# A change to a kernel

A Trainium2 kernel in raw Bass. Each change is traced through the code before it is run; then its result is given, and at the end why.

## The inputs

From the reference program:

~~~python
D_MODEL = 1024
BATCH = 1
SEQ = 2048
DEPTH = 1
DEC_BATCH = 1
DEC_SEQ = 64
PAST_LEN = 128
CHUNK = 64
ATTN_HEADS = 4
ATTN_HEAD_DIM = D_MODEL // 16
D_ATTN_QK = ATTN_HEADS * 2 * ATTN_HEAD_DIM
D_ATTN = ATTN_HEADS * 2 * ATTN_HEAD_DIM
REC_HEADS = 4
REC_KEY_DIM = D_MODEL // 8
REC_VAL_DIM = D_MODEL // 8
D_REC_K = REC_HEADS * REC_KEY_DIM
D_REC = REC_HEADS * REC_VAL_DIM
D_MIX = D_ATTN + D_REC
SPLIT_SIZES = (D_ATTN_QK, D_ATTN_QK, D_ATTN, D_ATTN, D_REC_K, D_REC_K, D_REC, D_REC)
PROJ_WIDTH = 2 * D_ATTN_QK + 2 * D_ATTN + 2 * D_REC_K + 2 * D_REC
Q_BLOCK = 128
EPS = 1e-6
ATTN_SCALE = ATTN_HEAD_DIM ** -0.5
kernel_name = 'hybrid_diffattn_hgrn2_streaming'
_drawn_inputs = setup_inputs
def setup_inputs(seed: int = 0) -> dict:
    key = jax.random.key(seed)
    ks = jax.random.split(key, 13)
    nrm = jax.random.normal
    f32 = jnp.float32
    return {
        'x_prompt': nrm(ks[0], (BATCH, SEQ, D_MODEL), f32),
        'x_sample': nrm(ks[1], (DEC_BATCH, DEC_SEQ, D_MODEL), f32),
        'cache_k': nrm(ks[2], (DEPTH, DEC_BATCH, PAST_LEN, ATTN_HEADS, 2 * ATTN_HEAD_DIM), f32),
        'cache_v': nrm(ks[3], (DEPTH, DEC_BATCH, PAST_LEN, ATTN_HEADS, 2 * ATTN_HEAD_DIM), f32),
        'state_h': 0.5 * nrm(ks[4], (DEPTH, DEC_BATCH, REC_HEADS, REC_KEY_DIM, REC_VAL_DIM), f32),
        'norm_g': 1.0 + 0.02 * nrm(ks[5], (DEPTH, D_MODEL), f32),
        'w_in': nrm(ks[6], (DEPTH, D_MODEL, PROJ_WIDTH), f32) * D_MODEL ** -0.5,
        'lambda_qk': 0.1 * nrm(ks[7], (DEPTH, 4, ATTN_HEAD_DIM), f32),
        'subln_g': 1.0 + 0.02 * nrm(ks[8], (DEPTH, 2 * ATTN_HEAD_DIM), f32),
        'rec_lb': 0.1 * nrm(ks[9], (DEPTH + 1, D_REC_K), f32),
        'rec_norm_g': 1.0 + 0.02 * nrm(ks[10], (DEPTH, REC_VAL_DIM), f32),
        'w_out': nrm(ks[11], (DEPTH, D_MIX, D_MODEL), f32) * D_MIX ** -0.5,
        'final_g': 1.0 + 0.02 * nrm(ks[12], (D_MODEL,), f32),
    }
def setup_inputs(seed=0):
    import zlib
    import numpy as np
    out = dict(_drawn_inputs(seed))
    spreads = {}
    factors = {}
    for name, (base, spread) in spreads.items():
        noise = np.random.default_rng([zlib.crc32(name.encode()), seed]).standard_normal(out[name].shape)
        drawn = base * np.exp(spread * noise) if base else spread * noise
        out[name] = jnp.asarray(drawn.astype(out[name].dtype))
    for name, factor in factors.items():
        out[name] = (out[name] * factor).astype(out[name].dtype)
    return out
~~~

## The kernel

This version passes the check below. Parts that the changes do not touch are left out, as marked.

~~~python
from contextlib import ExitStack
import numpy as np
import concourse.bass as bass
from concourse import mybir
P = 128
D_MODEL = 1024
SEQ = 2048
DEC = 64
PAST = 128
HEADS = 4
HD = 64
VD = 128
CHUNK = 64
KT = D_MODEL // P
PT = SEQ // P
NT = PT + 1
SAMPLE = NT - 1
# ... lines 18 to 29 left out
    return t if t < PT else CACHE_SLOT + 1
def keys_of(t):
    if t < PT:
        return 0, P * (t + 1)
    return CACHE_SLOT * P, PAST + DEC
def chunks_of(t):
    k0, n = keys_of(t)
    return [(k0 + c, min(512, n - c), c) for c in range(0, n, 512)]
def blocks_of(t, c):
    k0, w, _ = chunks_of(t)[c]
    return [(b, (k0 + b) // P, min(P, w - b)) for b in range(0, w, P)]
def slot3(t):
    return 2 if t == SAMPLE else t % 2
def lo_of(b, kt):
    before = 0 if b else 1
    if kt in LO_POOL:
        return "w_lo_pool", before * len(LO_POOL) + LO_POOL.index(kt) + 1
    return "w_lo_vec", before * (KT - len(LO_POOL)) + kt + 1 - sum(j < kt for j in LO_POOL)
def hi_of(b, kt):
    return (0 if b else KT) + kt + 1
NCH = sum(len(chunks_of(t)) for t in range(NT))
# ... lines 51 to 57 stand in the diff
def build(nc, x_prompt, x_sample, cache_k, cache_v, state_h, norm_g, w_in, lambda_qk, subln_g, rec_lb,
          rec_norm_g, w_out, final_g, y_prompt, y_sample, new_k_prompt, new_v_prompt, new_h_prompt,
          new_k_sample, new_v_sample, new_h_sample):
    f32, f32r, i32 = mybir.dt.float32, mybir.dt.float32r, mybir.dt.int32
    ALU, ACT, AX = mybir.AluOpType, mybir.ActivationFunctionType, mybir.AxisListType
    ctx = ExitStack()
    with ctx:
        def sb(name, shape, dt=f32):
            return ctx.enter_context(nc.sbuf_tensor(name, shape, dt))
        def ps(name):
            return ctx.enter_context(nc.psum_tensor(name, [P, 2, 512], f32))
        xs = nc.dram_tensor("xs", [NT, P, 2 * KT * P], f32).ap()
# ... lines 70 to 76 stand in the diff
        scores = sb("scores", [P, 2, SEQ])
        bias = sb("bias", [P, SEQ])
        at = sb("at", [P, 2, 512])
        qn = sb("qn", [P, 4, P])
        q2 = sb("q2", [P, 2, 2, P], f32r)
        kn = sb("kn", [P, 2, P])
        zz = sb("zz", [P, 2, P])
        ez = sb("ez", [P, 2, P])
        gate = sb("gate", [P, 3, 2, P])
        fb = sb("fb", [P, 3, P])
        rc = sb("rc", [P, 3, P])
        nb = sb("nb", [P, P])
        vr = sb("vr", [P, 3, P])
        lf = sb("lf", [P, P])
        qt = sb("qt", [P, P])
        kt_ = sb("kt_", [P, P])
        dd = sb("dd", [P, NX, P])
        xx = sb("xx", [P, NX, P])
        total = sb("total", [P, 3])
        kq = sb("kq", [P, 2, NS, P])
        kl, ql = kq[:, 0], kq[:, 1]
        masked = sb("masked", [P, NS - 1, P])
        causal = sb("causal", [P, NS - 1, P])
        st = sb("st", [P, P])
        kd = sb("kd", [P, P])
        state = sb("state", [P, P])
        state_s = sb("state_s", [P, P])
        mx = sb("mx", [P, 2, 2, P])
        junk = sb("junk", [P, 2 * P])
        junk_rows = (bias[:, D_MODEL:2 * D_MODEL],
                     dd[:, 0:8, :].rearrange("p a c -> p (a c)"))
        x_raw = (w_raw[:, 0, :], w_raw[:, 3, :])
        x_norm, x_gain = w_raw[:, 1, :], w_raw[:, 2, :]
        w_raw0 = ([scores[:, m, 1024 * a:1024 * a + 1024] for m in range(2) for a in range(2)]
                  + [vv[:, 8 * a:8 * a + 8, :].rearrange("p k c -> p (k c)") for a in range(2)]
                  + [bias[:, 1024 * a:1024 * a + 1024] for a in range(2)])
# ... lines 113 to 119 stand in the diff
        xn = vv[:, 0:2 * KT, :].rearrange("p (a k) c -> p a (k c)", a=2)
        kc = sb("kc", [P, 2, P])
        ident = sb("ident", [P, P])
        ones = sb("ones", [P, P])
        gains2 = sb("gains2", [P, 2, P])
        tables = (at[:, :, :].rearrange("p a c -> p (a c)").bitcast(i32), scores[:, 1, 1024:2048].bitcast(i32))
        lamv = masked[:, 0:2, :].rearrange("p a (b d) -> p (a b) d", b=2)
        lbr = sb("lbr", [P, 2, HEADS])
        lbw = sb("lbw", [P, 4, HEADS])
        lb = sb("lb", [P, HEADS])
        oml = sb("oml", [P, HEADS])
        lbh = sb("lbh", [P, 2])
        lam = sb("lam", [P, 6])
        half = sb("half", [P, 2])
        ssq = sb("ssq", [P, 2])
        ms = sb("ms", [P, 2])
        rs = sb("rs", [P, 2])
        tsq = sb("tsq", [P, 2])
        tms = sb("tms", [P, 2])
        trs = sb("trs", [P, 2])
        rsa = sb("rsa", [P, 1])
# ... lines 141 to 149 left out
        PER = dict(
            w_hi_ready=2 * KT, w_freed=2 * (KT - 1), proj_b=NT, proj_done=NT, a_evac=NT, b_evac=NT, qk_nat=NT, qk_hi=NT + 1,
# ... lines 152 to 166 left out
        S = {name: ctx.enter_context(nc.semaphore(name)) for name in list(PER) + [
            "x_in0", "x_in1", "gains_in", "const_in", *(f"raw_in{b}{kt}" for b in range(2) for kt in range(KT)), "xs_out0",
# ... lines 169 to 172 left out
            "apart", "f0_t", "f0_hi", "f0_lo", "fo_t", "fo_hi", "fo_lo", "fo_mm", "fo_add", "fo_sq", "fo_rs", "fo_y"]}
        def need(eng, h, name, n):
            eng.wait_ge(S[name], h * PER[name] + (PRIME.get(name, 0) + n))
        def apart(eng):
            eng.sem_inc(S["apart"], 1)
# ... lines 178 to 212 left out
        def _(sp):
            def raw_load(weights, b, kt):
                place = raw_piece(weights, b, kt)
                if weights is None:
                    sp.dma_start(place, w_out[0, kt * P:(kt + 1) * P, 512 * b:512 * b + 512]
                                 ).then_inc(S[f"raw_in{b}{kt}"], 16)
                else:
                    rows = w_in[0, kt * P:(kt + 1) * P, :].rearrange("p (g h c) -> p g h c", g=8, h=HEADS)
                    sp.dma_start(place.rearrange("p (g c) -> p g c", g=4),
                                 rows[:, 4 * b:4 * b + 4, bass.ds(weights, 1), :].rearrange("p g o c -> p g (o c)")
                                 ).then_inc(S[f"raw_in{b}{kt}"], 16)
# ... lines 224 to 241 left out
            for kt in range(2):
                raw_load(0, 1, kt)
            rows_load(1)
            for kt in range(2, KT):
                raw_load(0, 1, kt)
            for kt in range(KT):
                raw_load(0, 0, kt)
# ... lines 249 to 257 left out
            def mix_store(h, t):
                need(sp, h, "fin_done", t + 1)
                apart(sp)
                sp.dma_start(mix[t, :, :, bass.ds(h, 1), :].rearrange("p b o c -> p b (o c)"),
                             mx[:, t % 2, :, :]).then_inc(S[f"mix_out{t % 2}"], 16)
                if t == PT - 1:
                    sp.dma_start(new_h_prompt[0, 0, bass.ds(h, 1)].rearrange("o d v -> (o d) v"), state[:, :]
                                 ).then_inc(S["h_out"], 16)
            def sample_store(h):
                mix_store(h, SAMPLE)
                sp.dma_start(new_h_sample[0, 0, bass.ds(h, 1)].rearrange("o d v -> (o d) v"), state_s[:, :]
                             ).then_inc(S["hs_out"], 16)
            def load_heads(i, par):
                if not (isinstance(i, int) and i == 0):
                    sp.wait_ge(S["fo_t"], 2 * i + (par - 1))
                    apart(sp)
                sp.dma_start(heads_in[:, par, :],
                             mix[bass.ds(2 * i + par, 1)].rearrange("o p b h c -> (o p) (b h c)")
                             ).then_inc(S[f"mixin{par}"], 16)
            def head(h, last):
                def one_head(ap):
# ... lines 279 to 295 stand in the diff
                        sp.wait_ge(S[f"xs_out{t}"], 16 * XR_PER[t])
                    need(sp, h, "proj_done", done)
                    apart(sp)
                    x_load(t)
                for t in range(NT):
                    if first:
                        if t + 2 < NT:
                            rows_load(t + 2)
                        if t == 0:
                            xs_store(0)
                        if t < NT - 1:
                            xs_store(t + 1)
                    elif 1 <= t and t + 2 < NT:
                        need(sp, h, "proj_done", t)
                        apart(sp)
                        x_load(t + 2)
                    if t == 3:
                        if first:
                            need(sp, h, "proj_done", 1)
                        else:
                            need(sp, h - 1, "pv_done", NT)
                            apart(sp)
                            sp.wait_ge(S["hs_out"], 16 * h)
                            apart(sp)
                            need(sp, h - 1, "qk_t", NT + 1)
                        for d in range(2):
                            sp.dma_start(kc[:, :, HD * d:HD * d + HD],
                                         one_head(cache_k[0, 0]).rearrange("t (m e) -> t m e", m=2)
                                         ).then_inc(S["cache_in"], 16)
                        sp.dma_start(vv[:, CACHE_SLOT, :], one_head(cache_v[0, 0])).then_inc(S["cache_in"], 16)
                        sp.dma_start(state_s[:, :], state_h[0, 0, bass.ds(h, 1)].rearrange("o d v -> (o d) v")
                                     ).then_inc(S["cache_in"], 16)
                    if t == (SAMPLE - 1 if first else 2):
# ... lines 329 to 335 stand in the diff
                        need(sp, h, "proj_done", SAMPLE)
                        need(sp, h, "mix_out0", 16 * (EVEN - 1))
# ... lines 338 to 346 stand in the diff
                    r0, n = (t * P, P) if t < PT else (0, DEC)
                    sp.dma_start(one_head(ko[0, 0, r0:r0 + n]), kn[0:n, t % 2, :]).then_inc(S[f"k_out{t % 2}"], 16)
                    sp.dma_start(one_head(vo[0, 0, r0:r0 + n]), vv[0:n, slot_of(t), :]).then_inc(S["v_out"], 16)
# ... lines 350 to 357 stand in the diff
                        sample_store(h - 1)
            head(0, False)
            for h in range(1, HEADS - 1):
                head(h, False)
            head(HEADS - 1, True)
            def load_rows(i, par):
                sp.dma_start(rows_in[:, par, :], flat(x_rows[bass.ds(2 * i + par, 1)])
                             ).then_inc(S[f"rowsin{par}"], 16)
            def epi_store(i, par):
                sp.wait_ge(S["fo_y"], 2 * i + (par + 1))
                apart(sp)
                sp.dma_start(flat(y_rows[bass.ds(2 * i + par, 1)]), xn[:, par, :]).then_inc(S[f"y_out{par}"], 16)
            need(sp, HEADS - 1, "mix_out1", 16 * ODD)
            load_heads(1, 0)
            need(sp, HEADS - 1, "at_t", NCH - 1)
            for par in range(2):
                load_rows(0, par)
            need(sp, HEADS - 1, "neg_max", NT)
            sp.dma_start(gains[:, :], final_g.rearrange("(o d) -> o d", o=1).to_broadcast([P, D_MODEL])
                         ).then_inc(S["gains_in"], 16)
            load_heads(1, 1)
# ... lines 379 to 396 left out
            apart(sp)
            past(sp, "y_out1", 16 * ODD)
            apart(sp)
            need(sp, HEADS - 1, "k_out0", 16 * EVEN)
            apart(sp)
            need(sp, HEADS - 1, "k_out1", 16 * ODD)
            apart(sp)
            need(sp, HEADS - 1, "v_out", 16 * NT)
            apart(sp)
            need(sp, HEADS - 1, "h_out", 16)
            apart(sp)
            sp.wait_ge(S["hs_out"], 16 * HEADS)
            apart(sp)
        @block.tensor
        def _(pe):
# ... lines 412 to 414 left out
            def x_transposes(t):
# ... lines 416 to 420 left out
                for kt in range(KT):
# ... lines 422 to 425 left out
            def project(h, t, first):
                before = (h, t - 1) if t > 0 else None if first else (h - 1, SAMPLE)
# ... lines 428 to 430 left out
                if first:
# ... lines 432 to 435 left out
                steps = [(b, kt) for b in (1, 0) for kt in range(KT)]
                for b, kt in steps:
                    if kt == 0:
                        need(pe, h, ("a_evac", "pb_free")[b], t)
                    if b == 0 and kt == 6:
                        transpose_recurrence(h, t, first)
# ... lines 442 to 445 left out
                    if t == 0:
                        name, n = lo_of(b, kt)
                        need(pe, h, "w_hi_ready", hi_of(b, kt))
                        need(pe, h, name, n)
                    for part in range(2):
                        x = xr[:, slot, part, kt, :]
                        for w in ((w_hi, w_lo) if part == 0 else (w_hi,)):
                            last = mm(pab[:, b, :], x, w[:, kt, 512 * b:512 * b + 512],
                                      start=(kt == 0 and part == 0 and w is w_hi),
                                      stop=(kt == KT - 1 and part == 1))
                    if t == SAMPLE and kt < KT - 1:
                        last.then_inc(S["w_freed"], 1)
                    if b == 1 and kt >= 1:
                        if first and kt == (2 if t > 0 else KT - 1) and t < NT - 1:
# ... lines 460 to 462 left out
                    if b == 0 and kt == 0:
                        for c, m in units[KT - after:]:
                            qk(*before, c, m)
                    if kt == KT - 1:
                        last.then_inc(S[("proj_done", "proj_b")[b]], 1)
            def rec_scores(h, t):
# ... lines 469 to 479 left out
                apart(pe)
# ... lines 481 to 493 left out
            def attend(h, t, first, following):
# ... lines 495 to 500 left out
                if first and t + 2 < NT:
                    pe.wait_ge(S["x_lo"], t + 3)
                def transposes(c):
                    u = at_use(h, t, c)
                    need(pe, h, "t_evac", u - 1)
                    apart(pe)
                    need(pe, h, "combined", at_index[t, c] + 1)
                    apart(pe)
# ... lines 509 to 521 left out
                for c in range(len(chunks)):
# ... lines 523 to 526 left out
                    if c == len(chunks) - 1 and following:
                        transpose_qk(*following)
# ... lines 529 to 532 left out
            def transpose_recurrence(h, t, first):
                if first and t + 1 < NT:
# ... lines 535 to 567 left out
            def head(h, first):
                for t in range(NT):
                    project(h, t, first)
                    before = (h, t - 1) if t > 0 else None if first else (h - 1, SAMPLE)
                    if before:
                        attend(*before, first, (h, t))
# ... lines 574 to 585 left out
            def first_project():
                pe.wait_ge(S["fo_lo"], 1)
                need(pe, HEADS - 1, "a_evac", NT)
                for b, kt in [(b, kt) for b in (1, 0) for kt in range(KT)]:
# ... lines 590 to 593 left out
                    name, n = lo_of(b, kt)
                    need(pe, HEADS, "w_hi_ready", hi_of(b, kt))
                    need(pe, HEADS, name, n)
                    for part in range(2):
                        for w in ((w_hi, w_lo) if part == 0 else (w_hi,)):
                            last = mm(pab[:, b, :], xr[:, 0, part, kt, :], w[:, kt, 512 * b:512 * b + 512],
                                      start=(kt == 0 and part == 0 and w is w_hi),
                                      stop=(kt == KT - 1 and part == 1))
# ... lines 602 to 604 left out
            def epi_transposes(i, par):
# ... lines 606 to 608 left out
                for kt in range(KT):
# ... lines 610 to 612 left out
            def epi_project(i, par):
# ... lines 614 to 616 left out
                for kt in range(KT):
                    for part in range(2):
                        x = xr[:, par, part, kt, :]
                        for w in ((w_hi, w_lo) if part == 0 else (w_hi,)):
                            for b in range(2):
                                last = mm(bank[:, b, :], x, w[:, kt, 512 * b:512 * b + 512],
                                          start=(kt == 0 and part == 0 and w is w_hi),
                                          stop=(kt == KT - 1 and part == 1))
# ... lines 625 to 642 left out
        def _(act):
# ... lines 644 to 656 left out
            def split_weights(h, b, pieces):
                first = isinstance(h, int) and h < 0
                for kt in pieces:
                    if not first:
                        if kt < KT - 1:
                            need(act, h, "w_freed", (0 if b else KT - 1) + kt + 1)
                        else:
                            need(act, h, ("proj_done", "proj_b")[b], NT)
                    act.wait_ge(S[f"raw_in{b}{kt}"], (h + 1) * 16 + 16)
                    F(w_hi[:, kt, 512 * b:512 * b + 512], raw_piece(h + 1, b, kt), ACT.Copy
                      ).then_inc(S["w_hi_ready"], 1)
            x_square(0)
            split_weights(-1, 1, range(1))
            x_high(0)
            split_weights(-1, 1, range(1, 4))
            x_square(1)
            split_weights(-1, 1, range(4, KT))
            split_weights(-1, 0, range(KT))
# ... lines 675 to 741 left out
                  ).then_inc(S["qk_hi"], 1)
                if t == SAMPLE:
                    u = t_use["cache", t]
                    need(act, h, "qk_t", NT + 1)
                    s0 = CACHE_SLOT * P
                    F(kp[:, :, s0:s0 + P], tb[:, u % 2, 0:2 * P].rearrange("p (m c) -> p m c", m=2), ACT.Copy
                      ).then_inc(S["qk_hi"], 1)
            def softmax_exp(h, t):
                n = keys_of(t)[1]
                need(act, h, "neg_max", t + 1)
                for m in range(2):
                    last = F(scores[:, m, 0:n], scores[:, m, 0:n], ACT.Exp, bias=nmx[:, m:m + 1], scale=SCALE,
                             accum_out=sums[:, m:m + 1])
                last.then_inc(S["prob_ready"], 1)
            def decay_exp(h, t):
                need(act, h, "dist_ready", t + 1)
                if t > 0 or not (isinstance(h, int) and h == 0):
                    need(act, h, "k_decayed", t)
                    need(act, h, "q_decayed", t)
                F(xx[:, :, :], dd[:, :, :], ACT.Exp).then_inc(S["decay_ready"], 1)
            def head(h, first):
# ... lines 763 to 791 stand in the diff
                        copy_weights(*before, range(2, chunks))
                    copy_qk(h, t)
                    if before:
                        sum_squares(*before)
# ... lines 796 to 802 stand in the diff
                act.wait_ge(S[("f0_t", "fo_t")[part]], 1)
                F(xr[:, 0, 0, 4 * part:4 * part + 4, :].rearrange("p k c -> p (k c)"), pab[:, 1, :], ACT.Copy
                  ).then_inc(S[("f0_hi", "fo_hi")[part]], 1)
            def epi_hi(i, par):
                act.wait_ge(S["fo_t"], 2 * i + (par + 1))
                past(act, "fo_mm", 2 * i + (par - 1))
                F(xr[:, par, 0], tb[:, :, :], ACT.Copy).then_inc(S["fo_hi"], 1)
            def epi_square(i, par):
                past(act, "fo_add", 2 * i + (par + 1))
                F(junk_rows[par], rows_in[:, par, :], ACT.Square,
                  accum_out=tsq[:, par:par + 1]).then_inc(S["fo_sq"], 1)
            assert len(chunks_of(SAMPLE - 1)) == 4 and KT == 8
            head(0, True)
            for h in range(1, HEADS):
                head(h, False)
            softmax_exp(HEADS - 1, SAMPLE)
            epi_hi(0, 1)
            copy_decayed_keys(HEADS - 1, SAMPLE)
            copy_weights(HEADS - 1, SAMPLE, (0,))
            sum_squares(HEADS - 1, SAMPLE)
            epi_square(0, 0)
# ... lines 824 to 832 left out
        def _(dve):
# ... lines 834 to 838 left out
                setup[0] += 1
                ins.then_inc(S["vec_setup"], 1)
                dve.wait_ge(S["vec_setup"], setup[0])
            def x_normalise(t):
                dve.wait_ge(S["x_rs"], t + 1)
                stt(x_norm, x_raw[t % 2], trs[:, 0:1], x_gain, ALU.mult, ALU.mult).then_inc(S["x_rows"], 1)
            def x_low(t):
                dve.wait_ge(S["x_hi"], t + 1)
                tt(xr[:, t % XRING, 1].rearrange("p k c -> p (k c)"), tb[:, :, :].rearrange("p b c -> p (b c)"),
                   xr[:, t % XRING, 0].rearrange("p k c -> p (k c)").bitcast(f32), ALU.subtract
                   ).then_inc(S["x_lo"], 1)
            def split_weights(h, b, pieces):
                for kt in pieces:
                    need(dve, h + 1, "w_hi_ready", hi_of(b, kt))
                    half_ = slice(512 * b, 512 * b + 512)
                    tt(w_lo[:, kt, half_], raw_piece(h + 1, b, kt), w_hi[:, kt, half_].bitcast(f32), ALU.subtract
                       ).then_inc(S["w_lo_vec"], 1)
            v.memset(ones[:, :], 1.0)
            dve.wait_ge(S["gains_in"], 16)
            x_normalise(0)
            split_weights(-1, 1, (0,))
# ... lines 860 to 867 stand in the diff
                                       scalar=0.0, op0=ALU.mult, op1=ALU.add, accum_out=lam[:, j:j + 1]
                                       ).then_inc(S["lam_dots"], 1)
            setup_link(tt(lb[:, :], lbr[:, 0, :], lbr[:, 1, :], ALU.max))
            for r in range(2):
                tt(lbw[:, r, :], lbr[:, r, :], lb[:, :], ALU.subtract).then_inc(S["lb_shifted"], 1)
            dve.wait_ge(S["setup_exp"], 2)
            setup_link(tt(lam[:, 4:5], lam[:, 3:4], lam[:, 2:3], ALU.subtract))
            setup_link(v.tensor_scalar_add(lam[:, 5:6], lam[:, 4:5], -LAM_INIT))
            setup_link(tt(lb[:, :], lbw[:, 2, :], lbw[:, 3, :], ALU.add))
            setup_link(v.reciprocal(oml[:, :], lb[:, :]))
            setup_link(tt(lb[:, :], lbw[:, 2, :], oml[:, :], ALU.mult))
            setup_link(tt(oml[:, :], lbw[:, 3, :], oml[:, :], ALU.mult))
            setup_link(ts(gains2[:, 0, :], gains2[:, 0, :], 1.0 - LAM_INIT, None, ALU.mult))
            chain = [0]
            def link(h, ins):
                chain[0] += 1
                ins.then_inc(S["vec_chain"], 1)
                need(dve, h, "vec_chain", chain[0])
            def make_bias():
                dve.wait_ge(S["w_lo_pool"], LO_PER["w_lo_pool"])
                for part in range(2):
# ... lines 889 to 920 left out
            def recurrence_columns(h, t):
                need(dve, h, "b_evac", t + 1)
                ts(rc[:, 1, :], rc[:, 1, :], FMIN, None, ALU.max)
                tt(nb[:, :], pab[:, 1, 0:P], rc[:, 0, :], ALU.mult).then_inc(S["pb_free"], 1)
            def finish(h, t):
                need(dve, h, "rs_ready", t + 1)
                need(dve, h, "gates", t + 1)
                need(dve, h, f"mix_out{t % 2}", 16 * (t // 2))
                a = slot3(t)
                stt(mx[:, t % 2, 0, :], oar[:, 0, 0:P], rsa[:, 0:1], gate[:, a, 0, :], ALU.mult, ALU.mult)
                s = state if t < PT else state_s
                if t == 0:
                    need(dve, h, "h_out", 0)
                    v.tensor_copy(s[:, :], oar[:, 1, P:2 * P])
                else:
                    stt(s[:, :], s[:, :], total[:, a:a + 1], oar[:, 1, P:2 * P], ALU.mult, ALU.add)
                stt(mx[:, t % 2, 1, :], oar[:, 1, 0:P], rs[:, 1:2], gate[:, a, 1, :], ALU.mult, ALU.mult
                    ).then_inc(S["fin_done"], 1)
            def accumulate_decay(h, t):
                need(dve, h, "t_evac", rec_use(h, t) + 1)
                v.tensor_tensor_scan(dd[:, NX - 1, :], ones[:, :], lf[:, :], 0.0, ALU.mult, ALU.add
# ... lines 942 to 947 stand in the diff
                        u = qk_use["qk", t, c, m]
                        need(dve, h, "qk_done", qk_index[t, c, m] + 1)
                        if c > 0:
                            need(dve, h, "qk_free", u - 1)
                        apart(dve)
                        v.tensor_tensor_reduce(
                            out=scores[:, m, off:off + w], in0=qkb[:, u % 2, 0:w],
                            in1=bias[:, zero + off:zero + off + w], scale=1.0,
                            scalar=(mxs[:, m, c - 1:c] if c else -3e38), op0=ALU.add, op1=ALU.max,
                            accum_out=mxs[:, m, c:c + 1]).then_inc(S["qk_free"], 1)
                    if c == 0 and len(chunks) > 1:
                        finish(*before)
                    if c == 1:
                        apply_decay(h, t)
                need(dve, h, "qk_free", u + 1)
                ts(nmx[:, :], mxs[:, :, len(chunks) - 1], -SCALE, None, ALU.mult).then_inc(S["neg_max"], 1)
# ... lines 964 to 970 stand in the diff
                link(body, stt(cneg[:, :], sums[:, 0:1], rsum[:, 1:2], lam[:, 5:6], ALU.mult, ALU.mult))
                for _, w, off in chunks_of(t):
                    stt(scores[:, 0, off:off + w], scores[:, 1, off:off + w], cneg[:, 0:1], scores[:, 0, off:off + w],
                        ALU.mult, ALU.add).then_inc(S["combined"], 1)
            def apply_decay(h, t):
                at_last = P - 1 if t < PT else DEC - 1
                need(dve, h, "decay_ready", t + 1)
                v.tensor_copy(total[:, slot3(t):slot3(t) + 1], xx[:, NX - 1, at_last:at_last + 1])
                tt(kl[:, :, :], kt_[:, :].unsqueeze(1).to_broadcast([P, NS, P]), xx[:, 0:NS, :], ALU.mult
                   ).then_inc(S["k_decayed"], 1)
            def head(h, first):
                chain[0] = 0 if first else -2
                head_start(h)
                for t in range(NT):
                    before = (h, t - 1) if t > 0 else None if first else (h - 1, SAMPLE)
                    recurrence_columns(h, t)
                    if before:
                        sum_scores(*before)
                        combine(*before, h)
                    if first and t == 0:
                        x_low(1)
                    if t == SAMPLE and h == HEADS - 1:
                        first_lo(0)
                    if t == SAMPLE:
                        split_weights(h, 1, (0, 1))
                    accumulate_decay(h, t)
                    if t == SAMPLE:
                        split_weights(h, 1, (3,))
                    if first and t + 2 < NT:
                        x_normalise(t + 2)
# ... lines 1001 to 1007 stand in the diff
                    if t == SAMPLE:
# ... lines 1009 to 1015 stand in the diff
                dve.wait_ge(S[("f0_hi", "fo_hi")[part]], 1)
                blocks = slice(4 * part, 4 * part + 4)
                tt(xr[:, 0, 1, blocks, :].rearrange("p k c -> p (k c)"), pab[:, 1, :],
                   xr[:, 0, 0, blocks, :].rearrange("p k c -> p (k c)").bitcast(f32), ALU.subtract
                   ).then_inc(S[("f0_lo", "fo_lo")[part]], 1)
            def epi_lo(i, par):
                dve.wait_ge(S["fo_hi"], 2 * i + (par + 1))
                tt(xr[:, par, 1].rearrange("p k c -> p (k c)"), tb[:, :, :].rearrange("p b c -> p (b c)"),
                   xr[:, par, 0].rearrange("p k c -> p (k c)").bitcast(f32), ALU.subtract
                   ).then_inc(S["fo_lo"], 1)
            def epi_add(i, par):
                dve.wait_ge(S[f"rowsin{par}"], 16 * i + 16)
                apart(dve)
                dve.wait_ge(S["fo_mm"], 2 * i + (par + 1 + PRIME["fo_mm"]))
                rows = rows_in[:, par, :]
                tt(rows, (pab, qkb)[par][:, :, :].rearrange("p b c -> p (b c)"), rows, ALU.add
                   ).then_inc(S["fo_add"], 1)
            def epi_normalise(i, par):
                dve.wait_ge(S["fo_rs"], 2 * i + (par + 1))
                past(dve, f"y_out{par}", 16 * i)
                stt(xn[:, par, :], rows_in[:, par, :], trs[:, par:par + 1], gains[:, :],
# ... lines 1037 to 1062 left out
        def _(pool):
# ... lines 1064 to 1066 left out
            def setup_link(ins):
                setup[0] += 1
                ins.then_inc(S["pool_setup"], 1)
                pool.wait_ge(S["pool_setup"], setup[0])
            g.memset(half[:, :], -0.5)
            g.memset(ident[:, :], 0.0)
            setup_link(g.memset(causal[:, :, :], 1.0))
            g.affine_select(out=ident[:, :], in_=ident[:, :], compare_op=ALU.not_equal, fill=1.0, base=0,
                            pattern=[[-1, P]], channel_multiplier=1).then_inc(S["masks_ready"], 1)
            def row_scale(ready, signal, n, par):
                pool.wait_ge(S[ready], n)
                apart(pool)
                g.tensor_scalar(tms[:, par:par + 1], tsq[:, par:par + 1], 1.0 / D_MODEL, EPS, ALU.mult, ALU.add
                                ).then_inc(S[signal + "_mean"], 1)
                pool.wait_ge(S[signal + "_mean"], n)
                g.tensor_tensor(trs[:, par:par + 1], tms[:, par:par + 1], half[:, 0:1], ALU.pow
                                ).then_inc(S[signal], 1)
            def split_weights(h, b, pieces):
                for kt in pieces:
                    need(pool, h + 1, "w_hi_ready", hi_of(b, kt))
                    half_ = slice(512 * b, 512 * b + 512)
                    g.tensor_tensor(w_lo[:, kt, half_], raw_piece(h + 1, b, kt), w_hi[:, kt, half_].bitcast(f32),
                                    ALU.subtract).then_inc(S["w_lo_pool"], 1)
# ... lines 1090 to 1096 stand in the diff
            for part in range(2):
                g.iota(tables[part], pattern=[[-2, 1024]], base=2 * (SEQ - P - 1024 * part),
                       channel_multiplier=2).then_inc(S["table_ready"], 1)
            def keep(out, pattern, base, step):
                return g.affine_select(out=out, in_=out, compare_op=ALU.is_ge, fill=0.0, base=base,
                                       pattern=pattern, channel_multiplier=step)
            for j, size in enumerate((BASE,) + tuple(2 * s for s in HALVES)):
                nblk = P // size
                out = causal[:, j, :].rearrange("p (b r) -> p b r", b=nblk)
                setup_link(keep(out, [[-size, nblk], [0, size]], 0, 1))
                if j == 0:
                    setup_link(keep(out, [[size, nblk], [1, size]], 0, -1))
                else:
                    setup_link(keep(out, [[size, nblk], [0, size]], size // 2 - 1, -1))
                    setup_link(keep(out, [[0, nblk], [1, size]], -(size // 2), 0))
            chain = [0]
            def link(h, ins):
                chain[0] += 1
                ins.then_inc(S["pool_chain"], 1)
                need(pool, h, "pool_chain", chain[0])
            def gates(h, t):
# ... lines 1118 to 1120 left out
            def apply_decay(h, t):
                need(pool, h, "decay_ready", t + 1)
                g.tensor_tensor(ql[:, :, :], qt[:, :].unsqueeze(1).to_broadcast([P, NS, P]), xx[:, NX - NS:NX, :],
                                ALU.mult).then_inc(S["q_decayed"], 1)
            def head_scales(h, t, body):
                need(pool, h, "sumsq", t + 1)
                apart(pool)
# ... lines 1128 to 1130 left out
            def exponents(h, t):
                n = P if t < PT else DEC
                need(pool, h, "cum_ready", t + 1)
                cum = dd[:, NX - 1, :]
                sub = ALU.subtract
                for j, s in enumerate(HALVES):
                    c = cum.rearrange("p (b a r) -> p b a r", a=2, r=s)
                    o = dd[:, 2 + j, :].rearrange("p (b a r) -> p b a r", a=2, r=s)
                    ref = c[:, :, 0, s - 1:s].to_broadcast([P, P // (2 * s), s])
                    g.tensor_tensor(o[:, :, 0, :], ref, c[:, :, 0, :], sub)
                    g.tensor_tensor(o[:, :, 1, :], c[:, :, 1, :], ref, sub)
                c = cum.rearrange("p (b r) -> p b r", r=BASE)
                ref = c[:, :, 1:2].to_broadcast([P, P // BASE, BASE])
                g.tensor_tensor(dd[:, 1, :].rearrange("p (b r) -> p b r", r=BASE), ref, c, sub)
                g.tensor_tensor(dd[:, NX - 2, :].rearrange("p (b r) -> p b r", r=BASE), c, ref, sub)
                g.tensor_tensor(dd[:, 0, 0:n], cum[:, n - 1:n].to_broadcast([P, n]), cum[:, 0:n], sub
                                ).then_inc(S["dist_ready"], 1)
            def head(h, first):
                chain[0] = 0 if first else -2
                for t in range(NT):
                    before = (h, t - 1) if t > 0 else None if first else (h - 1, SAMPLE)
# ... lines 1152 to 1158 stand in the diff
                    if before:
                        head_scales(*before, h)
                    apply_decay(h, t)
                    gates(h, t)
                    if t == SAMPLE:
                        split_weights(h, 0, LO_POOL)
            head(0, True)
            for h in range(1, HEADS):
                head(h, False)
            head_scales(HEADS - 1, SAMPLE, HEADS - 1)
            assert chain[0] == PER["pool_chain"]
            with pool.Fori(0, PAIRS) as i:
                for par in range(2):
                    row_scale("fo_sq", "fo_rs", 2 * i + (par + 1), par)
            row_scale("fo_sq", "fo_rs", NT, 0)
_INS = ["x_prompt", "x_sample", "cache_k", "cache_v", "state_h", "norm_g", "w_in", "lambda_qk", "subln_g", "rec_lb",
        "rec_norm_g", "w_out", "final_g"]
_OUTS = [(1, SEQ, D_MODEL), (1, DEC, D_MODEL), (1, 1, SEQ, HEADS, 2 * HD), (1, 1, SEQ, HEADS, VD),
         (1, 1, HEADS, VD, VD), (1, 1, DEC, HEADS, 2 * HD), (1, 1, DEC, HEADS, VD), (1, 1, HEADS, VD, VD)]
# ... lines 1178 to 1184 stand in the diff
        arrays[f"in_{name}"] = a
        args.append(nc.dram_tensor(f"in_{name}", a.shape, mybir.dt.from_np(a.dtype), kind="ExternalInput").ap())
    for i, shape in enumerate(_OUTS):
        args.append(nc.dram_tensor(f"out_{i}", shape, mybir.dt.float32, kind="ExternalOutput").ap())
    build(nc, *args)
    r = run_bass_kernel_spmd(nc, [arrays], core_ids=[0])
    return tuple(r.results[0][f"out_{i}"] for i in range(len(_OUTS)))
~~~

## The check

Each version is built for the chip and then run in the instruction-level simulator with its race detector on. The run must end, and the outputs must be finite and agree with the reference within bounds. A version can fail by a data race, a semaphore race, a deadlock, NaN or inf, wrong values, a read of memory that it has not written, or a refusal by the build. The simulator fills memory that was never written with NaN and refuses most reads of bytes that still belong to an earlier tile. The race detector takes semaphore waits and drains, with what follows from them, as order. Queue order serves between TensorE's matmuls and transposes, except in the row-tile case below; on another engine it does not order a compute instruction's write after an earlier compute instruction's read, whatever the distance. It also counts as data races, when nothing orders them, two engines on one PSUM bank and 32-partition quadrant, reads included; two matmuls from different row tiles of one tiling mode into one bank and quadrant; and two Pool instructions in which different Q7 cores both read or both write the same 16 partitions, the cores being counted from each operand's start partition. A wait on an engine's compute instruction covers its earlier compute instructions. Most reads of SBUF or PSUM bytes last written under another tensor's name are refused, padding included.

## Change 1, to the kernel above

~~~diff
--- before.py
+++ after.py
@@ -51,7 +51,7 @@
 T_USES = NCH + 2 * NT + 1
 QK_USES = 2 * NCH + 2 * NT
 XRING = 3
-LO_POOL = (2, 6)
+LO_POOL = (2, 4, 6)
 LO_PER = dict(w_lo_vec=2 * (KT - len(LO_POOL)), w_lo_pool=2 * len(LO_POOL))
 EVEN, ODD = (NT + 1) // 2, NT // 2
 PAIRS = PT // 2
@@ -70,7 +70,7 @@
         mix = nc.dram_tensor("mix", [NT, P, 2, HEADS, VD], f32).ap()
         w_hi = sb("w_hi", [P, KT, 1024], f32r)
         w_lo = sb("w_lo", [P, KT, 1024], f32r)
-        w_raw = sb("w_raw", [P, 4, 1024])
+        w_raw = sb("w_raw", [P, 8, 1024])
         xr = sb("xr", [P, XRING, 2, KT, P], f32r)
         kp = sb("kp", [P, 2, SLOTS * P], f32r)
         vv = sb("vv", [P, SLOTS, VD])
@@ -113,7 +113,7 @@
         w_halves = w_raw[:, :, :].rearrange("p s (a c) -> p (s a) c", a=2)
         def raw_piece(weights, b, kt):
             first = isinstance(weights, int) and weights == 0
-            return w_raw0[kt][:, 512 * b:512 * b + 512] if first else w_halves[:, kt, :]
+            return w_raw0[kt][:, 512 * b:512 * b + 512] if first else w_halves[:, KT * (1 - b) + kt, :]
         gains = bias[:, 0:D_MODEL]
         heads_in = xr[:, 2].rearrange("p a k c -> p a (k c)").bitcast(f32)
         rows_in = scores[:, :, SEQ - D_MODEL:SEQ]
@@ -279,17 +279,12 @@
                     return ap[:, bass.ds(h, 1), :].rearrange("t o d -> t (o d)")
                 first = isinstance(h, int) and h == 0
                 following = None if last else h + 1
-                def raw_ahead(kt):
+                def raw_ahead(b, kt):
                     if not first:
-                        name, n = lo_of(0, kt)
+                        name, n = lo_of(b, kt)
                         need(sp, h, name, n)
                         apart(sp)
-                    raw_load(following, 1, kt)
-                def raw_behind(kt):
-                    name, n = lo_of(1, kt)
-                    need(sp, h + 1, name, n)
-                    apart(sp)
-                    raw_load(following, 0, kt)
+                    raw_load(following, b, kt)
                 def ahead_load(h, done, t):
                     assert (done - 1) % XRING == t
                     if first:
@@ -329,7 +324,10 @@
                         if first:
                             sp.wait_ge(S["x_t"], NT)
                         for kt in range(KT):
-                            raw_ahead(kt)
+                            raw_ahead(1, kt)
+                    if t == 5:
+                        for kt in range(KT):
+                            raw_ahead(0, kt)
                     if not last and t >= NT - 2:
                         ahead_load(h, t, 2 if t == NT - 2 else 0)
                     if t == SAMPLE and last:
@@ -338,9 +336,6 @@
                         load_heads(0, 0)
                         need(sp, h, "mix_out1", 16 * (ODD - 1))
                         load_heads(0, 1)
-                    if t == SAMPLE:
-                        for kt in range(2):
-                            raw_behind(kt)
                     need(sp, h, "a_evac", t + 1)
                     apart(sp)
                     ko, vo = (new_k_prompt, new_v_prompt) if t < PT else (new_k_sample, new_v_sample)
@@ -350,8 +345,6 @@
                     if t == SAMPLE:
                         if not last:
                             ahead_load(h, NT, 1)
-                        for kt in range(2, KT):
-                            raw_behind(kt)
                     if t > 0:
                         mix_store(h, t - 1)
                     elif not first:
@@ -763,29 +756,31 @@
                 chain[0] = 0
                 for t in range(NT):
                     before = (h, t - 1) if t > 0 else None if first else (h - 1, SAMPLE)
+                    if t == SAMPLE:
+                        split_weights(h, 1, range(6))
                     recurrence_columns(h, t)
+                    if t == SAMPLE:
+                        split_weights(h, 1, (6, 7))
                     if before:
                         softmax_exp(*before)
                     if first and t + 2 < NT:
                         x_square(t + 2)
                     if t == SAMPLE and h == HEADS - 1:
                         first_hi(0)
-                    if t == SAMPLE:
-                        split_weights(h, 1, (0, 1))
                     if before:
                         copy_decayed_keys(*before)
                     if t == 0:
                         need(act, h, "head_set", 1)
                     copy_recurrence(h, t)
                     if t == SAMPLE:
-                        split_weights(h, 1, (2, 3))
+                        split_weights(h, 0, (0, 1))
                     chunks = len(chunks_of(before[1])) if before else 0
                     attention_columns(h, t, lambda c: copy_weights(*before, (c,)) if c < chunks else None)
                     if t == SAMPLE:
                         for c in range(4):
                             if c >= 2:
                                 copy_weights(h, t - 1, (c,))
-                            split_weights(h, 1, (4 + c,))
+                            split_weights(h, 0, (2 + c,))
                         if h == HEADS - 1:
                             first_hi(1)
                     elif before:
@@ -796,7 +791,7 @@
                     decay_exp(h, t)
                     gate_sigmoids(h, t)
                     if t == SAMPLE:
-                        split_weights(h, 0, range(KT))
+                        split_weights(h, 0, (6, 7))
                     if first and t + 2 < NT:
                         x_high(t + 2)
             def first_hi(part):
@@ -860,8 +855,8 @@
             x_low(0)
             split_weights(-1, 1, (1, 3))
             x_normalise(1)
-            split_weights(-1, 1, (4, 5, 7))
-            split_weights(-1, 0, (0, 1, 3, 4, 5, 7))
+            split_weights(-1, 1, (5, 7))
+            split_weights(-1, 0, (0, 1, 3, 5, 7))
             dve.wait_ge(S["const_in"], 80)
             for j in range(2):
                 v.tensor_tensor_reduce(out=nb[:, HD * j:HD * j + HD], in0=lamv[:, 2 * j, :], in1=lamv[:, 2 * j + 1, :], scale=1.0,
@@ -942,6 +937,8 @@
                                      ).then_inc(S["cum_ready"], 1)
             def biased_scores(h, t, before):
                 chunks = chunks_of(t)
+                if t == SAMPLE:
+                    apply_decay(h, t)
                 zero = SEQ - P - P * (t if t < PT else 1)
                 for c, (_, w, off) in enumerate(chunks):
                     for m in range(2):
@@ -964,7 +961,8 @@
                 if len(chunks) == 1:
                     if before:
                         finish(*before)
-                    apply_decay(h, t)
+                    if t < SAMPLE:
+                        apply_decay(h, t)
             def combine(h, t, body):
                 need(dve, h, "prob_ready", t + 1)
                 link(body, v.reciprocal(rsum[:, :], sums[:, :]))
@@ -1001,7 +999,7 @@
                     if first and t == 0:
                         make_bias()
                     if t == SAMPLE:
-                        split_weights(h, 1, (4, 5, 7))
+                        split_weights(h, 1, (5, 7))
                     if t == SAMPLE and h == HEADS - 1:
                         first_lo(1)
                     split_qk(h, t)
@@ -1009,7 +1007,7 @@
                         split_weights(h, 0, (0, 1, 3))
                     biased_scores(h, t, before)
                     if t == SAMPLE:
-                        split_weights(h, 0, (4, 5, 7))
+                        split_weights(h, 0, (5, 7))
                     if first and t + 2 < NT:
                         x_low(t + 2)
             def first_lo(part):
@@ -1090,7 +1088,7 @@
             row_scale("x_sq", "x_rs", 1, 0)
             split_weights(-1, 1, (2,))
             row_scale("x_sq", "x_rs", 2, 0)
-            split_weights(-1, 1, (6,))
+            split_weights(-1, 1, (4, 6))
             split_weights(-1, 0, LO_POOL)
             name, n = lo_of(0, 3)
             pool.wait_ge(S[name], n)
@@ -1152,7 +1150,7 @@
                     if first and t + 2 < NT:
                         row_scale("x_sq", "x_rs", t + 3, 0)
                     if t == SAMPLE:
-                        split_weights(h, 1, (2,))
+                        split_weights(h, 1, (2, 4))
                     exponents(h, t)
                     if t == SAMPLE:
                         split_weights(h, 1, (6,))
@@ -1178,7 +1176,7 @@
 def kernel(**inputs):
     import concourse.bacc as bacc
     from concourse.bass_utils import run_bass_kernel_spmd
-    nc = bacc.Bacc("TRN2", target_bir_lowering=False, num_devices=1)
+    nc = bacc.Bacc("TRN2", target_bir_lowering=False, num_devices=1, dynamic_dma_scratch_size=1024)
     arrays, args = {}, []
     for name in _INS:
         a = np.ascontiguousarray(inputs[name])
~~~

### Trace

1. The diff in order, no judgement.
- `LO_POOL` becomes `(2, 4, 6)`, so `LO_PER` gives `w_lo_vec` 10 and `w_lo_pool` 6 per head.
- `w_raw` grows from `[P, 4, 1024]` to `[P, 8, 1024]`. `raw_piece` uses index `KT * (1 - b) + kt`.
- SP: `raw_ahead(b, kt)` waits on `lo_of(b, kt)`. b=1 loads stay in place, b=0 loads go to t == 5, and `raw_behind` disappears from SAMPLE.
- ACT: at SAMPLE, b=1 pieces 0-5 come before `recurrence_columns` and 6-7 after. b=0 pieces 0-1, 2-5 and 6-7 are spread later.
- DVE: piece 4 leaves every split list. `apply_decay` at SAMPLE moves ahead of the score loop.
- Pool: piece 4 joins the b=1 lists.
- Builder: `dynamic_dma_scratch_size=1024`.

2. Space. `w_raw` adds 16384 bytes per partition.
- Large tensors: w_hi, w_lo and w_raw 98304; xr 24576; kp with 18 slots (CACHE_SLOT taken as 16) 18432; vv 9216; scores 16384; bias 8192; at 4096. Total 179200.
- qn, q2 4096; kn, zz, ez 3072; gate 3072; fb, rc, vr 4608; nb, lf, qt, kt_ 2048. Total 196096.
- The definition of NX is left out. `dd[:, 0:8, :]` needs at least 8. With five halves NX = 9 and NS = 7, so dd and xx take 9216, kq 7168, masked and causal 6144. Total 218624.
- st, kd, state, state_s 2048; mx 2048; junk, kc 2048; ident, ones 1024; gains2 1024. Total 226816. Small tensors, padded to 32 bytes each, add about 800, giving about 227600.
- The Trainium skill's SBUF page gives 224 KiB = 229376 active, less the descriptor scratch. With scratch 1024 the limit is about 223 KiB, so roughly 700 bytes remain.
- A sixth half would add 3072, and the old kernel would then exceed its own limit of about 208 KiB. That case is excluded. The fit is close but holds. The printed DMAs are issued from SP, and the DMA page says HWDGE has no SBUF descriptor ring.

3. Piece map. b=1 uses halves 0-7 (slots 0-3); b=0 uses halves 8-15 (slots 4-7). `x_raw`, `x_norm` and `x_gain` occupy slots 0-3 only. In head 0, b=1 loads still follow `sp.wait_ge(S["x_t"], NT)`. b=0 loads at t == 5 touch only slots 4-7, which no printed line has used. ACT, DVE, Pool and SP all use the same `raw_piece`. Closed.

4. Can the head 0 load at t == 5 meet the earlier wait for 16 on `raw_in0{kt}`? At t == 3 SP has `need(sp, h, "proj_done", 1)`. That increment follows PE's b=0, kt=7 step at t=0, which waited for `w_hi_ready` 16 and all lo counts. ACT's wait for 16 had therefore passed. The next wait is (0+1)*16+16 = 32. In head 1, t == 5 waits for head 1's `lo_of(0, kt)`; that lo waited for `w_hi_ready`, so both readers are finished. The same reasoning covers b=1 with `lo_of(1, kt)`, and w_out in head 3.

5. Lo counts. `lo_of(1, 7)` = vec 7+1-3 = 5; `lo_of(0, 3)` = 5+4-1 = 8; `lo_of(0, 7)` = 10. `lo_of(1, 4)` = pool 2 and `lo_of(0, 6)` = pool 6.
- Vec order in a head: 0,1; 3; 5,7; then 0,1,3; 5,7. Setup: 0; 1,3; 5,7; then 0,1,3,5,7. Both match.
- Pool order: (2,4),(6),(2,4,6). Setup: (2),(4,6),(2,4,6). Both match.

6. Piece 4 moves engines in setup, where it lies in `vv[:, 0:8]`. Later evacuation into vv follows b=0's projection, and PE needed pool count 5 for `lo_of(0, 4)` there. The iota into `scores[:, 1, 1024:2048]` overwrites `w_raw0[3]`; `lo_of(0, 3)` covers both halves of piece 3. `make_bias` waits for the full `LO_PER["w_lo_pool"]`, now 6. The race question closes there.

7. ACT order at SAMPLE. `w_hi_ready` counts come as b=1 0-5, 6-7, then b=0 0-1, 2-5 (c = 0..3), 6-7. That equals `hi_of` 1..16. Writes to w_hi b=1 piece kt wait for `w_freed` kt+1, incremented by that step's last matmul; b=0 waits for 7+kt+1; piece 7 waits for `proj_b` or `proj_done` NT.

8. Does ACT, waiting for `w_freed` 1..6 before `recurrence_columns(h, 16)`, block PE? PE's b=1 steps need `pb_free` 16, from DVE iteration 15, and the qk units of tile 15. From the third unit on, their `qk_free` comes from `biased_scores(h, 15)`, whose `finish(h, 14)` and decay wait rely on ACT's iteration 15. Nothing of ACT's iteration 16 is needed in PE's b=1 steps. No cycle is found.
- `raw_in1` in head 0 comes from SP t == 15 after `x_t` NT. Those transposes sit in projections up to tile 15. No cycle there either.

9. DVE's early `apply_decay(h, 16)` waits for `decay_ready` 17. ACT reaches `decay_exp` after `copy_qk`, `sum_squares(h, 15)` and Pool's `dist_ready` 17. `cum_ready` comes from `accumulate_decay`, already issued; `split_qk` is also earlier on DVE, as are `combined` for tile 15 and `w_hi_ready` 12's consumers. Tile 16's `qk_free` and `finish(h, 15)` feed none of the printed predecessors. PE's internal attend lines are left out, so one placement stays unseen.

10. Is overwriting `kl` still ordered once `finish(h, 15)` no longer precedes it? PE reads kl for tile 15. `finish` used to supply the order through `rs_ready`. The new order is `decay_ready` 17: ACT issued it after `sum_squares(h, 15)`, which reads PE's finished output in `oar`, and the check says a wait on an engine's compute instruction covers its earlier compute instructions. `total` slot 2 differs from tile 15's slot 1, and its old reader ran sixteen tiles earlier with many round trips since. `if t < SAMPLE` prevents a second call.

11. Waits removed with `raw_behind`: the lo b=1 waits of h+1. Following SP actions carry their own: `ahead_load` has `proj_done`, `mix_store` has `fin_done`, `load_rows` has `at_t`, gains has `neg_max` NT, `load_heads(1, ...)` has `fo_t`. No orphan is found.

12. Weighing. No printed line yields a fault. The riskiest access is the early `kl` write, closed by `need(dve, h, "decay_ready", t + 1)`. Residual risks are the narrow SBUF fit and an unseen PE wait leading to a deadlock. The forecast is that the version passes.

Verdict before the run: it passes the check (chance of passing: 83 in 100).

### Result

The version passed the check. It also gave the right result on a Trainium2 chip.

## Why change 1 passed

A near version failed with a data race:

~~~text
RaceCondition: Single-core race (core 0)
WRITE(w_lo) without proper synchronization with prior op READ(w_lo) which is PE instruction #22, but this WRITE is only synchronized with PE instructions through #8.
Prior Instruction I-1129 :  PE Matmult out=[dt.float32@pab_set+512:[[1024, 128], [1, 512]]] in=[dt.float32r@w_lo_set+4608:[[8192, 128], [1, 512]], dt.float32r@xr_set+512:[[6144, 128], [1, 128]]] start_tensor_calc=False stop_tensor_calc=False tile_size=(128, 128) tile_position=(0, 0) 
[cut]
~~~

From that version to this one:

~~~diff
--- before.py
+++ after.py
@@ -856,5 +856,5 @@
             split_weights(-1, 1, (1, 3))
             x_normalise(1)
-            split_weights(-1, 1, (4, 5, 7))
+            split_weights(-1, 1, (5, 7))
             split_weights(-1, 0, (0, 1, 3, 5, 7))
             dve.wait_ge(S["const_in"], 80)
@@ -1087,7 +1087,7 @@
                                     ALU.subtract).then_inc(S["w_lo_pool"], 1)
             row_scale("x_sq", "x_rs", 1, 0)
-            split_weights(-1, 1, (2, 4))
+            split_weights(-1, 1, (2,))
             row_scale("x_sq", "x_rs", 2, 0)
-            split_weights(-1, 1, (6,))
+            split_weights(-1, 1, (4, 6))
             split_weights(-1, 0, LO_POOL)
             name, n = lo_of(0, 3)
~~~

The easiest place to break is ownership of weight piece 4. `LO_POOL = (2, 4, 6)` makes `lo_of(1, 4)` return `w_lo_pool` 2, so PE waits for Pool's write alone. DVE must then never write that piece. Here DVE's setup lists are (0), (1, 3), (5, 7) and (0, 1, 3, 5, 7): ten increments, equal to `LO_PER`. Pool's are (2), (4, 6) and (2, 4, 6): six.

The near version kept 4 in DVE's `split_weights(-1, 1, (4, 5, 7))` while Pool also wrote it. The message's PE read at `w_lo_set+4608` is 4*1024 + 512, piece 4 of half b=1. PE may read after Pool's second increment, and nothing orders DVE's duplicate write after that read. The message does not name the writer, so DVE is likely. Its extra increment also shifts the counts: `lo_of(1, 5)` is `w_lo_vec` 4, which piece 4 would meet there, with eleven increments in setup. The list `(5, 7)` removes both. Pool's order 2, 4, 6 is the same in both versions.

The rule is in the code, one owner and one count per piece, and the message confirms it. For the moved `apply_decay`, `need(dve, h, "decay_ready", t + 1)` supplies the order.

The trace in hindsight. Step 5 decided it: it listed DVE's and Pool's orders for setup and for a head, against `lo_of`. Recounted, they give ten and six, each piece once, which is what the near version broke. The space sum in step 2 recounts to 226816 before small tensors, but NX, NS and the 18 slots rest on left-out definitions; the build settles that it fits. Steps 8 to 10 rest partly on left-out PE and ACT lines; the simulator pass settles the deadlock and the early `kl` write for the checker. The right result on the chip is a separate run.

To carry over. When a piece of work moves from one engine to another, check every list, setup lists included, so that each piece has one writer and each semaphore's increments match the counting function in order and total.
